# A change to a kernel

A Trainium2 kernel in Tile. Each change is traced through the code before it is run; then its result is given, and at the end why.

## The inputs

From the reference program:

~~~python
D_MODEL = 1024
BATCH = 1
SEQ = 512
DEPTH = 1
SSM_WIDTH = D_MODEL
SSM_GROUP = 16
SSM_GROUPS = SSM_WIDTH // SSM_GROUP
SSM_STATE = 64
SSM_CHUNK = 128
DT_MIN = 1e-3
DT_MAX = 1e-1
HEAD_DIM = 64
HEADS_PER_GROUP = D_MODEL // 128
DILATED_GROUPS = ((128, 1), (512, 4), (2048, 16))
N_DIL = len(DILATED_GROUPS)
ATTN_WIDTH = HEADS_PER_GROUP * HEAD_DIM
QKV_WIDTH = N_DIL * ATTN_WIDTH
ROPE_DIM = HEAD_DIM // 4
ROPE_THETA = 500000.0
Q_BLOCK = 128
NEG_INF = -1e30
EPS = 1e-6
SPLITS = (SSM_WIDTH, SSM_WIDTH, QKV_WIDTH, QKV_WIDTH, QKV_WIDTH, ATTN_WIDTH, D_MODEL, D_MODEL)
IN_WIDTH = sum(SPLITS)
kernel_name = "hybrid_s5_dilated_attn_gated_block"
~~~

## The kernel

This version passes the check below. Parts that the changes do not touch are left out, as marked.

~~~python
import math
from contextlib import ExitStack, nullcontext
import numpy as np
import concourse.bass as bass
import concourse.tile as tile
from concourse import mybir
from concourse.masks import make_identity
from concourse._compat import with_exitstack
F32 = mybir.dt.float32
F32R = mybir.dt.float32r
I32 = mybir.dt.int32
AF = mybir.ActivationFunctionType
ALU = mybir.AluOpType
AX = mybir.AxisListType
PSUM = bass.MemoryType.PSUM
DRAM = bass.MemoryType.DRAM
P = 128
D = 1024
S = 512
KT = D // P
NB = S // P
G = 64
N = 64
Q = 16
T = 8
C = S // T
NJ = 8
NI = C // NJ
HD = 64
NP = 4
NG = 3
U0, ZS0, Q0, K0, V0, ZA0, RS0, RA0 = 0, 1024, 2048, 3584, 5120, 6656, 7168, 8192
EPS = 1e-6
BIG = 1e30
MAGIC = 12582912.0
# ... lines 36 to 38 left out
GELU_C = 0.7978845608028654
# ... lines 40 to 43 left out
PI_LO = float(np.nextafter(np.float32(math.pi), np.float32(0)))
INV_FREQ = [float(np.float32(np.float64(500000.0) ** np.float64(np.float32(-2.0 * i / 16.0)))) for i in range(8)]
@with_exitstack
def tile_hybrid_block(ctx: ExitStack, tc: tile.TileContext, x, positions, norm_w, w_in, lam_re, lam_im,
# ... lines 48 to 50 left out
    act, dve, pool, sp = nc.scalar, nc.vector, nc.gpsimd, nc.sync
    last = [None]
    in_order = [False]
    def follow():
        return tc.issue_after(last[0].ins) if in_order[0] else nullcontext()
    class pe:
        @staticmethod
        def matmul(*a, **k):
            with follow():
                last[0] = nc.tensor.matmul(*a, **k)
        @staticmethod
        def transpose(*a, **k):
            with follow():
                last[0] = nc.tensor.transpose(*a, **k)
    dbg = dbg or {}
    cst = ctx.enter_context(tc.tile_pool(name="cst", bufs=1))
    wp = ctx.enter_context(tc.tile_pool(name="wp", bufs=3))
    big = ctx.enter_context(tc.tile_pool(name="big", bufs=1))
    tmp = ctx.enter_context(tc.tile_pool(name="tmp", bufs=6))
    sml = ctx.enter_context(tc.tile_pool(name="sml", bufs=2))
    dram = ctx.enter_context(tc.tile_pool(name="dram", bufs=1, space=DRAM))
    psum = ctx.enter_context(tc.tile_pool(name="psum", bufs=1, space=PSUM))
    deal = {"p": [0, 1, 2], "g": [3, 4, 5, 6, 7]}
    dealt = {"p": 0, "g": 0}
    def ps_tile(kind, name):
        tags = deal[kind]
        dealt[kind] += 1
        return psum.tile([P, 512], F32, name=name, tag="b%d" % tags[dealt[kind] % len(tags)])
    scr_t = big.tile([P, 4096], F32, name="scr", tag="s4")
    scr_o = [0]
    def scr(shape, dtype=F32):
        n = int(np.prod(shape[1:]))
        o = scr_o[0]
        scr_o[0] += n
        assert scr_o[0] <= 4096
        v = scr_t[0:shape[0], o:o + n]
        if len(shape) == 3:
            v = v.rearrange("p (a b) -> p a b", b=shape[2])
        elif len(shape) == 4:
            v = v.rearrange("p (a b c) -> p a b c", b=shape[2], c=shape[3])
        return v if dtype == F32 else v.bitcast(dtype)
    def bank(name):
        return ps_tile("g", name)
    def pj_tile():
        return ps_tile("p", "pj")
    def t2k(name, dtype=F32):
        return tmp.tile([P, 512], dtype, name=name, tag="t2k")
    def split(hi, lo, src, scale=1.0, lo_eng=None):
        e = lo_eng or dve
        act.activation(hi, src, AF.Copy, scale=scale)
        if scale == 1.0:
            e.tensor_tensor(lo, src, hi.bitcast(F32), op=ALU.subtract)
        else:
            e.scalar_tensor_tensor(lo, src, scale, hi.bitcast(F32), op0=ALU.mult, op1=ALU.subtract)
    def rsqrt(y, v, shape, ta, tb, iters=3):
        dve.tensor_scalar(ta.bitcast(I32), v.bitcast(I32), 1, None, op0=ALU.logical_shift_right)
        dve.tensor_scalar(y.bitcast(I32), ta.bitcast(I32), -1.0, float(0x5F3759DF), op0=ALU.mult, op1=ALU.add)
        for _ in range(iters):
            dve.tensor_tensor(ta, y, y, op=ALU.mult)
            dve.scalar_tensor_tensor(tb, ta, -0.5, v, op0=ALU.mult, op1=ALU.mult)
            dve.scalar_tensor_tensor(y, tb, 1.5, y, op0=ALU.add, op1=ALU.mult)
    def rsqrt_pair(y, v, h, ta, tb, iters=3):
        dve.tensor_scalar(ta.bitcast(I32), v.bitcast(I32), 1, None, op0=ALU.logical_shift_right)
        dve.tensor_scalar(y.bitcast(I32), ta.bitcast(I32), -1.0, float(0x5F3759DF), op0=ALU.mult, op1=ALU.add)
        dve.tensor_scalar(h, v, -0.5, None, op0=ALU.mult)
        cols = [slice(i, i + 1) for i in range(2)]
        for _ in range(iters):
            for c in cols:
                dve.tensor_scalar(tb[:, c], y[:, c], y[:, c], h[:, c], op0=ALU.mult, op1=ALU.mult)
            for c in cols:
                dve.scalar_tensor_tensor(y[:, c], tb[:, c], 1.5, y[:, c], op0=ALU.add, op1=ALU.mult)
    def mm3(o, lh, ll, rh, rl, first, last):
        pe.matmul(o, lh, rh, start=first, stop=False, skip_group_check=True)
        pe.matmul(o, lh, rl, start=False, stop=False, skip_group_check=True)
        pe.matmul(o, ll, rh, start=False, stop=last, skip_group_check=True)
    plan, loaded, look = [], [], 2
    n_ra = 2
    def call(at, i):
        for n, f in at:
            if n == i:
                f()
    def section(w, k0, k1, *cols):
        return [w[0][k0 * P:k1 * P, c:c + n] for c, n in cols]
    def cm_spec(w, c0, kts=KT):
        return (section(w, 0, kts, (c0, P)), kts, P)
    def tok_spec(w, *cols):
        return [(section(w, 4 * h, 4 * h + 4, *cols), 4, 256) for h in range(2)]
    def wide_spec(w, *cols):
        return [(section(w, 2 * h, 2 * h + 2, *cols), 2, 512) for h in range(4)]
# ... lines 140 to 152 left out
    def head(base, g, hp):
        return (base + g * 512 + hp * P, P)
# ... lines 155 to 169 left out
    def prefetch(n):
        while len(loaded) < min(n, len(plan)):
            loaded.append(load_w(len(loaded)))
    def get_w():
        i = taken[0]
        taken[0] += 1
        prefetch(i + 1 + look)
        return loaded[i]
    raws_in = {}
    last_act = [None]
    def fetch_w(i, raw=None):
        srcs, kts, cols = plan[i]
        if raw is None:
            raw = wp.tile([P, kts, cols], F32, name="w_raw", tag="w_raw", bufs=2)
        w = cols // len(srcs)
        for n, s in enumerate(srcs):
            sp.dma_start(raw[:, :, n * w:(n + 1) * w], s.rearrange("(k p) c -> p k c", p=P))
        raws_in[i] = raw
    def queued_after(ins):
        return tc.issue_after(ins) if ins else nullcontext()
    def load_w(i, hi_behind=None, lo_behind=None):
        if i not in raws_in:
            fetch_w(i)
        raw = raws_in.pop(i)
        _, kts, cols = plan[i]
        hi = wp.tile([P, kts, cols], F32R, name="w_hi", tag="w_hi")
        lo = wp.tile([P, kts, cols], F32R, name="w_lo", tag="w_lo")
        with queued_after(hi_behind):
            last_act[0] = act.activation(hi, raw, AF.Copy).ins
        with queued_after(lo_behind):
            dve.tensor_tensor(lo, raw, hi.bitcast(F32), op=ALU.subtract)
        return hi, lo
    def cm_unit(rh, rl, kts=KT, ps=None, at=()):
        hi, lo = get_w()
        if ps is None:
            ps = pj_tile()
        for k in range(kts):
            if k % 2 == 0:
                call(at, k // 2)
            mm3(ps, hi[:, k], lo[:, k], rh[:, k], rl[:, k], k == 0, k == kts - 1)
        return ps
    ident = cst.tile([P, P], F32, name="ident")
    make_identity(nc, ident)
    nw8 = big.tile([KT, P], F32, name="nw8", tag="s7a")
    act.dma_start(nw8, norm_w[0].rearrange("(k p) -> k p", p=P))
# ... lines 215 to 220 left out
    nwc = cst.tile([P, KT], F32, name="nwc")
    wcol = cst.tile([P, NG, 2], F32, name="wcol")
    room = cst.tile([P, 80], F32, name="room")
    pool.memset(room[:, 0:1], 0.0)
    hT_hi = cst.tile([P, KT, S], F32R, name="hT_hi")
    hT_lo = cst.tile([P, KT, S], F32R, name="hT_lo")
    nps = bank("nps")
    pe.transpose(nps[:, 0:KT], nw8, ident[:KT, :KT])
    dve.tensor_copy(nwc, nps[:, 0:KT])
    warm = bank("warm")
    with tc.issue_after(last[0].ins):
        for i in range(48):
            pe.transpose(warm[:, 128 * (i % 4):128 * (i % 4) + 128], ident, ident)
    x_all = big.tile([P, NB, D], F32, name="x_all", tag="s3")
    x_t = [x_all[:, r] for r in range(NB)]
    xv = x[0].rearrange("(i r) d -> r i d", r=NB)
    w_early = big.tile([P, 4, KT, P], F32, name="w_early", tag="s2")
    for r in range(NB):
        sp.dma_start(x_t[r], xv[r])
        if r in (1, 2):
            fetch_w(r - 1)
# ... lines 242 to 249 left out
    junk = big.tile([P, D], F32, name="junk", tag="s6a")
    def square(r):
        with queued_after(last_act[0]):
            last_act[0] = act.activation(junk, x_t[r], AF.Square, accum_out=ss[:, r:r + 1]).ins
# ... lines 254 to 258 left out
    for h in range(2):
        w = slice(2 * h, 2 * h + 2)
        if h == 0:
            dve.tensor_scalar(ms[:, 0:1], ss[:, 0:1], 1.0 / D, EPS, op0=ALU.mult, op1=ALU.add)
# ... lines 263 to 268 left out
        if h == 0:
            loaded.append(load_w(0, last_act[0], scaled))
        lo_done = scaled
        banks = [bank("hps") for _ in range(4)]
        for kk in range(KT):
            ps = banks[kk % 4][:, 256 * (kk // 4):256 * (kk // 4) + 256]
            for r in range(2):
                pe.transpose(ps[:, r * P:(r + 1) * P], x_t[2 * h + r][:, kk * P:(kk + 1) * P], ident)
        for kk in range(KT):
            t, w = slice(256 * h, 256 * h + 256), nwc[:, kk:kk + 1]
            src = banks[kk % 4][:, 256 * (kk // 4):256 * (kk // 4) + 256]
            with queued_after(last_act[0]):
                last_act[0] = hi_done = act.activation(hT_hi[:, kk, t], src, AF.Copy, scale=w).ins
            with queued_after(lo_done):
                lo_done = dve.scalar_tensor_tensor(hT_lo[:, kk, t], src, w, hT_hi[:, kk, t].bitcast(F32),
                                                   op0=ALU.mult, op1=ALU.subtract).ins
        if h == 0:
            loaded.append(load_w(1, last_act[0], lo_done))
            square(2)
            loaded.append(load_w(2, last_act[0], lo_done))
            square(3)
    if "hT" in dbg:
        sp.dma_start(dbg["hT"], hT_hi.bitcast(F32).rearrange("p k s -> p (k s)"))
    ud = dram.tile([8, Q, 8, T, C], F32, name="ud")
    def load_u(j, Uj=None):
        if Uj is None:
            Uj = t2k("Uj")
        sp.dma_start(Uj, ud[j].rearrange("q g s c -> s q g c"))
        return Uj.rearrange("p (g c) -> p g c", g=8)
    coefs = [None]
    def coef(dst, p0, a1, a2, n0, n1, t, eng):
        n, ng = n1 - n0, dst.shape[1]
        sh = [P, ng, n, Q]
        gs = slice(p0, p0 + ng)
        ar = AT[:, 0, gs, n0:n1].unsqueeze(3).broadcast_to(sh)
        ai = AT[:, 1, gs, n0:n1].unsqueeze(3).broadcast_to(sh)
        tv = t[:, 0:ng * n * Q].rearrange("p (g k q) -> p g k q", g=ng, k=n)
        dve.tensor_tensor(dst, a1.unsqueeze(2).broadcast_to(sh), ar, op=ALU.mult)
        eng.tensor_tensor(tv, a2.unsqueeze(2).broadcast_to(sh), ai, op=ALU.mult)
        coefs[0] = dve.tensor_tensor(dst, dst, tv, op=ALU.add).ins
    copied = []
    def u_unit(j, at=(), ps=None):
        if ps is None:
            ps = cm_unit(hT_hi, hT_lo, at=at)
        uT = t2k("uT")
        copied.append(act.copy(uT.rearrange("p (h r i j) -> p r j i h", h=2, r=4, i=NI),
                               ps.rearrange("p (r j i h) -> p r j i h", r=4, h=2, i=NI)).ins)
        sp.dma_start(ud[j].rearrange("q g s c -> g q (s c)"), uT)
    def w_unit(j):
        ba = ab[j % 2][:, 0:8 * T * Q].rearrange("p (a g k q) -> p a g k q", a=2, g=4, k=T)
        p4 = slice(4 * j, 4 * j + 4)
        for a in range(2):
            coef(ba[:, a], 4 * j, BB[:, 1 + a, p4], BB[:, a, p4], 1, T + 1, ab[2][:, 512 * a:], dve)
        W = big.tile([P, 8, P], F32, name="W", tag=("s6a", "s6b")[j % 2])
        for h in range(2):
            ps = bank("wps")
            for g in range(4):
                pe.transpose(ps[:, g * P:(g + 1) * P], ba[:, h, g].rearrange("p k q -> p (k q)"), ident)
            act.copy(W[:, 4 * h:4 * h + 4].rearrange("p g n -> p (g n)"), ps)
        return W
    sza = cst.tile([P, NP, S], F32, name="sza")
    early = {}
    Xs = Xsv = None
    W0, K0B, V0B, Y0 = 16, 49, 74, 88
    def x_unit(j, W):
        Uj = early.pop(j) if j in early else load_u(j)
        ps = bank("xps")
        pv = ps.rearrange("p (a g c) -> p a g c", a=2, g=4)
        for g in range(4):
            for a in range(2):
                for h in range(2):
                    pe.matmul(pv[64 * h:64 * h + 64, a, g, :], W[:, 4 * a + g, 64 * h:64 * h + 64], Uj[:, 2 * g + h, :],
                              start=True, stop=True, skip_group_check=True)
        for a in range(2):
            act.copy(Xsv[:, a, 4 * j:4 * j + 4, NJ:C], pv[:, a, :, 0:C - NJ])
            act.copy(Xsv[:, a, 4 * j:4 * j + 4, 0:NJ], pv[:, a, :, C - NJ:C])
    for i in range(3):
        fetch_w(3 + i, w_early[:, 1 + i])
    first = [(get_w(), pj_tile()) for _ in range(3)]
    for h in range(2):
        t = slice(256 * h, 256 * h + 256)
        for i, ((hi, lo), ps) in enumerate(first):
            passes = [(k, n) for k in range(KT) for n in (0, 2, 1)]
            if h == 0 and i:
                passes = [(k, n) for k in range(KT) for n in (0, 1)] + [(k, 2) for k in range(KT)]
            for m, (k, n) in enumerate(passes):
                pe.matmul(ps[:, t], (hi, hi, lo)[n][:, k], (hT_hi, hT_lo, hT_hi)[n][:, k, t], start=m == 0,
                          stop=m == len(passes) - 1, skip_group_check=True)
    for j in range(3):
        u_unit(j, ps=first[j][1])
# ... lines 359 to 379 left out
    def sincos(sn, cs, ang, shape, pfx, new=None):
# ... lines 381 to 388 left out
        with queued_after(copied[0]):
            act.activation(sn, r, AF.Sin)
            act.activation(cs, r, AF.Sin, scale=0.5)
        dve.scalar_tensor_tensor(cs, cs, -2.0, cs, op0=ALU.mult, op1=ALU.mult)
        dve.tensor_scalar(cs, cs, 1.0, None, op0=ALU.add)
# ... lines 394 to 406 left out
    pw = big.tile([G, 2, 9, N], F32, name="pw", tag="s7a")
# ... lines 408 to 426 left out
    tq = big.tile([G, 2, 4, N], F32, name="tq", tag="s7b")
    for n in (1, 2, 4):
        br_ = pw[:, 0:1, n - 1:n, :].broadcast_to([G, 2, n, N])
        bi_ = pw[:, 1:2, n - 1:n, :].broadcast_to([G, 2, n, N])
        a = pw[:, :, 0:n, :]
        o = pw[:, :, n:2 * n, :]
# ... lines 433 to 435 left out
        dve.tensor_tensor(o[:, 1], o[:, 1], tq[:, 0, 0:n], op=ALU.add)
    in_order[0] = True
    H = G // 2
    AT = cst.tile([P, 2, H, 9], F32, name="AT")
    fT = cst.tile([P, 2, H], F32, name="fT")
    pool.memset(AT[:, 0, :, 8:9], 1.0)
    pool.memset(AT[:, 1, :, 8:9], 0.0)
    idg = ident[:G, :G].rearrange("p (m two) -> p two m", two=2)
    A4 = cst.tile([P, 2, 2, H], F32, name="A4")
    dd = big.tile([P, 4096], F32, name="dd", tag="s1")
    D1 = dd[:, 0:1024].rearrange("p (a g q) -> p a g q", a=2, g=H)
    BB = dd[:, 2560:4096].rearrange("p (a g q) -> p a g q", a=3, g=H)
    bv = [b[0].rearrange("(m two) n q -> two n m q", two=2) for b in (b_re, b_im)]
    for h in range(2):
        for a in range(2):
            sp.dma_start(D1[64 * h:64 * h + 64, a], bv[a][h])
    nca = 8 * 9 * Q
    abt = big.tile([P, 4096], F32, name="ab", tag="s5")
    ab = [abt[:, i * nca:(i + 1) * nca] for i in range(3)]
    fr, fi = (fT[:, i:i + 1, :].unsqueeze(3).broadcast_to([P, 2, H, Q]) for i in range(2))
    tb = ab[0][:, 0:1024].rearrange("p (a g q) -> p a g q", a=2, g=H)
    def f_turn():
        pf = bank("ftp")
        for i in range(2):
            for h in range(2):
                pe.matmul(pf[64 * h:64 * h + 64, i * H:(i + 1) * H], pw[:, i, 8], idg[:, h], start=True, stop=True,
                          skip_group_check=True)
        act.copy(fT.rearrange("p a g -> p (a g)"), pf[:, 0:2 * H])
        pool.tensor_tensor(tb, D1, fi, op=ALU.mult)
        dve.tensor_tensor(BB[:, 1:3], D1, fr, op=ALU.mult)
        dve.tensor_tensor(BB[:, 2], BB[:, 2], tb[:, 0], op=ALU.add)
        dve.tensor_tensor(BB[:, 1], BB[:, 1], tb[:, 1], op=ALU.subtract)
        act.activation(BB[:, 0], BB[:, 2], AF.Copy, scale=-1.0)
    def a_turn():
        ps = bank("atp")
        for i in range(2):
            for k in range(8):
                for h in range(2):
                    o = i * 8 * H + (7 - k) * H
                    pe.matmul(ps[64 * h:64 * h + 64, o:o + H], pw[:, i, k], idg[:, h], start=True, stop=True,
                              skip_group_check=True)
        for i in range(2):
            act.copy(AT[:, i, :, 0:8], ps[:, i * 8 * H:(i + 1) * 8 * H].rearrange("p (k g) -> p g k", k=8))
# ... lines 479 to 484 left out
    def wx(j):
        if j < 8:
            Ws[j] = w_unit(j)
            if j not in early:
                early[j] = load_u(j)
        if j > 0:
            x_unit(j - 1, Ws.pop(j - 1))
    gd = dram.tile([2, KT, P, S], F32, name="gd")
    def gate_tile():
        return tmp.tile([P, 512], F32, name="th", tag="th", bufs=2)
    def silu2(dst, ps):
        th = gate_tile()
        act.activation(th, ps, AF.Tanh, scale=0.5)
        dve.scalar_tensor_tensor(dst, th, 1.0, ps, op0=ALU.add, op1=ALU.mult)
    def za_unit(c, at=()):
        ps = cm_unit(hT_hi, hT_lo, at=at)
        silu2(sza[:, c], ps)
    def zs_unit(c, at=()):
        ps = cm_unit(hT_hi, hT_lo, at=at)
        z = t2k("z")
        silu2(z, ps)
        sp.dma_start(gd[0, c], z)
    def rs_unit(c, at=()):
        ps = cm_unit(hT_hi, hT_lo, at=at)
        th = gate_tile()
        act.activation(th, ps, AF.Tanh, scale=0.5)
        sp.dma_start(gd[1, c], th)
    rad = dram.tile([KT, P, S], F32, name="rad")
    def ra_unit(c, at=()):
        ps = cm_unit(hT_hi, hT_lo, at=at)
        th = gate_tile() if c <= n_ra else t2k("th")
        act.activation(th, ps, AF.Tanh, scale=0.5)
        sp.dma_start(rad[c], th)
    colt = scr([P, P])
    pool.iota(colt, pattern=[[1, 4], [4, 32]], base=0, channel_multiplier=0, allow_small_or_imprecise_dtypes=True)
    rowt = scr([P, 1])
    jk = scr([P, P])
    dve.tensor_tensor_reduce(jk, colt, ident, 1.0, 0.0, ALU.mult, ALU.add, rowt)
    maskA = cst.tile([P, 2, P], F32, name="maskA")
    dve.tensor_scalar(maskA[:, 0], colt, rowt, BIG, op0=ALU.is_lt, op1=ALU.mult)
    dve.tensor_scalar(maskA[:, 1], colt, rowt, BIG, op0=ALU.is_gt, op1=ALU.mult)
    maskB = cst.tile([P, 2, P], F32, name="maskB")
    dli = scr([P, P], I32)
    dlf = scr([P, P])
    pool.iota(dli, pattern=[[1, P]], base=128, channel_multiplier=-1)
    dve.tensor_copy(dlf, dli)
    dve.tensor_scalar(maskB[:, 0], dlf, 128.0, BIG, op0=ALU.is_gt, op1=ALU.mult)
# ... lines 532 to 551 left out
    def v0_unit(hp, V, at=()):
        ps = cm_unit(hT_hi, hT_lo, at=at)
        vt = t2k("vt")
        act.copy(vt.rearrange("p (b r j) -> p r b j", r=4, b=4), ps.rearrange("p (r b j) -> p r b j", r=4, b=4))
        def finish():
            pt = bank("vtp")
            for b in range(NB):
                pe.transpose(pt[:, b * P:(b + 1) * P], vt[:, b * P:(b + 1) * P], ident)
            act.copy(V[:, 0].rearrange("p b c -> p (b c)"), pt)
        return finish
    def v_granule(hp, V, at=()):
        pss = tok_granule(at)
        for b in range(2):
            act.copy(V[:, 1:3, 2 * b:2 * b + 2], pss[b].rearrange("p (r g c) -> p g r c", r=2, g=2))
    def new_v():
        return big.tile([P, NG, NB, P], F32, name="V", tag="s6a")
    scn = big.tile([P, 4096], F32, name="scn", tag="s3")
    A4x = scn[:, 0:1024].rearrange("p (o a m) -> p o a m", o=2, a=2)
    tas = [scn[:, 1024 * i:1024 * i + 1024].rearrange("p (o a m) -> p o a m", o=2, a=2) for i in (1, 2)]
    E = scn[:, 3072:3584].rearrange("p (a m) -> p a m", a=2)
# ... lines 572 to 574 left out
    H = G // 2
    def scan_tables():
        dve.tensor_copy(A4x.rearrange("p o a m -> p (o a) m").rearrange("p x (g j) -> p (x g) j", j=NJ),
                        A4.rearrange("p o a g -> p (o a g)").unsqueeze(2).broadcast_to([P, 4 * H, NJ]))
        for k in range(3):
            re, im = (A4[:, 0, 0], A4[:, 1, 0]) if k == 0 else (pwx[:, k - 1, 0], pwx[:, k - 1, 1])
# ... lines 581 to 589 left out
    def step(dst, prev, x):
        ta = tas[n_ta[0] % 2]
        n_ta[0] += 1
        sh = [P, 2, 2 * H, NJ]
        dve.tensor_tensor(ta.rearrange("p o a (g j) -> p o (a g) j", j=NJ),
                          prev.rearrange("p a g j -> p (a g) j").unsqueeze(1).broadcast_to(sh),
                          A4x.rearrange("p o a (g j) -> p o (a g) j", j=NJ), op=ALU.mult)
        tv = ta.rearrange("p o a (g j) -> p o a g j", j=NJ)
        dve.tensor_tensor(dst, x, tv[:, :, 0], op=ALU.add)
        dve.tensor_tensor(dst, dst, tv[:, :, 1], op=ALU.add)
    Ev = E.rearrange("p a (g j) -> p a g j", j=NJ)
    def run_end(i):
        step(Ev, Xs[:, :, :, 1] if i == 1 else Ev, Xs[:, :, :, (i + 1) % NI])
    def run_carry(j):
        t = tas[0][:, :, :, 0:H]
        dve.tensor_tensor(t, Ev[:, :, :, j - 1].unsqueeze(1).broadcast_to([P, 2, 2, H]), A64, op=ALU.mult)
        cur = Ev[:, :, :, j]
        for i in range(2):
            dve.tensor_tensor(cur, cur, t[:, :, i], op=ALU.add)
    def run_first():
        S0 = Xs[:, :, :, 0]
        dve.tensor_copy(S0[:, :, :, 1:NJ], Ev[:, :, :, 0:NJ - 1])
        dve.memset(S0[:, :, :, 0:1], 0.0)
    def tables_last():
        with tc.issue_after(coefs[0]):
            scan_tables()
    scan_work = [tables_last]
    scan_work += [lambda i=i: run_end(i) for i in range(1, NI)]
    scan_work += [lambda j=j: run_carry(j) for j in range(1, NJ)]
    scan_work += [run_first]
    scan_work += [lambda i=i: step(Xs[:, :, :, i], Xs[:, :, :, i - 1], Xs[:, :, :, i]) for i in range(1, NI)]
    V = new_v()
    fin = []
    def filler(kind, c, at):
        if kind == "v0":
            fin.append(v0_unit(0, V, at))
        elif kind == "v":
            v_granule(0, V, at)
        else:
            {"u": u_unit, "za": za_unit, "zs": zs_unit, "rs": rs_unit, "ra": ra_unit}[kind](c, at=at)
    Mb = [dd[:, o:o + 1024].rearrange("p (g k) -> p g k", g=8) for o in (0, 1024, 2048)]
    idp = ident.rearrange("p (m two q) -> p two m q", two=2, q=Q)
    def ca_load(j):
        cn = sml.tile([P, P], F32, name="cn")
        rows = slice(j * P, (j + 1) * P)
        sp.dma_start(cn[:, 0:64], c_re[0].rearrange("g p n -> (g p) n")[rows])
        sp.dma_start(cn[:, 64:128], c_im[0].rearrange("g p n -> (g p) n")[rows])
        dg = sml.tile([Q, 8, Q], F32, name="dg", bufs=3)
        sp.dma_start(dg.rearrange("q g p -> q (g p)"), d_skip[0:1, rows].to_broadcast([Q, P]))
        pool.tensor_tensor(dg, dg, ident[0:Q, 0:Q].unsqueeze(1).broadcast_to([Q, 8, Q]), op=ALU.mult)
        cns[j], dgs[j] = cn, dg
    def ca_turn(j):
        cn = cns.pop(j)
        ps = bank("cps")
        for i in range(2):
            a = 1 - i
            for h in range(2):
                pe.matmul(ps[64 * h:64 * h + 64, 64 * i:64 * i + 64], cn[:, 64 * a:64 * a + 64], idp[:, h],
                          start=True, stop=True, skip_group_check=True)
        p3 = sml.tile([P, 3, 4, Q], F32, name="p3")
        p3f = p3.rearrange("p a g q -> p (a g q)")
        act.copy(p3f[:, 0:64], ps[:, 64:128])
        act.activation(p3f[:, 64:192], ps[:, 0:128], AF.Copy, scale=-1.0)
        p3s[j] = p3
    def ca_coef(j):
        p3 = p3s.pop(j)
        ca = ab[j % 3].rearrange("p (a g k q) -> p a g k q", a=2, g=4, k=9)
        for a in range(2):
            coef(ca[:, a], 4 * j, p3[:, a], p3[:, a + 1], 0, 9, abt[:, 3 * nca:], dve)
        cas[j] = ca
    def m_unit(j, ca, dg):
        kt = big.tile([Q, 8, T, Q], F32, name="kt", tag=("s7a", "s7b")[j % 2])
        ps = [bank("kps") for _ in range(2)]
        for c in range(2):
            for m in range(4):
                for h in range(2):
                    sl = slice(64 * h, 64 * h + 64)
                    pe.matmul(ps[h][32 * m:32 * m + Q, 0:P], BB[sl, 1 + c, 4 * j + m, :], ca[sl, c, m, 1:9, :],
                              start=c == 0, stop=c == 1, skip_group_check=True, tile_position=(64 * h, 32 * m))
        for m in range(4):
            for h in range(2):
                act.copy(kt[:, 2 * m + h].rearrange("q k p -> q (k p)"), ps[h][32 * m:32 * m + Q, 0:P])
        pool.tensor_tensor(kt[:, :, T - 1, :], kt[:, :, T - 1, :], dg, op=ALU.add)
        M = Mb[j % 3]
        for t in range(T):
            pool.dma_start(M[Q * t:Q * t + Q, :, 0:P - Q * t], kt[:, :, t:].rearrange("q g k p -> q g (k p)"))
        return M
    def y_unit(j, ca, M, Uj):
        ysb = t2k("ysb").rearrange("c (t m) -> c t m", t=4)
        ps = [bank("yps") for _ in range(2)]
        def o(m, h, f):
            return ps[h][64 - 64 * f:128 - 64 * f, m * C:(m + 1) * C]
        for m in range(4):
            for h in range(2):
                for f in range(2):
                    pe.matmul(o(m, h, f), Uj[:, 2 * m + h, :], M[:, 2 * m + h, 64 * f:64 * f + 64], start=m == 0, stop=False,
                              skip_group_check=True)
        for m in range(4):
            for a in range(2):
                for f in range(2):
                    for h in range(2):
                        sl = slice(64 * h, 64 * h + 64)
                        pe.matmul(o(m, h, f), Xsv[sl, a, 4 * j + m], ca[sl, a, m, 4 * f:4 * f + 4, :], start=False,
                                  stop=a == 1, skip_group_check=True)
        yv = ysb.rearrange("c t (m two q) -> c two m t q", two=2, q=Q)
        for h in range(2):
            act.copy(yv[:, h], ps[h][:, 0:256].rearrange("c (m t q) -> c m t q", m=4, t=4))
        return ysb
    def g_unit(j, ysb, gT_hi, gT_lo):
        yT = bank("yT")
        for r in range(NB):
            pe.transpose(yT[:, r * P:(r + 1) * P], ysb[:, NB - 1 - r], ident)
        yv = yT.rearrange("p (r h i j) -> p r j i h", h=2, r=4, i=NI)
        s = t2k("gs")
        sv = s.rearrange("p (r j i h) -> p r j i h", r=4, h=2, i=NI)
        act.copy(sv, yv)
        q = t2k("gq")
        act.activation(q, s, AF.Square, scale=math.sqrt(0.044715))
        dve.scalar_tensor_tensor(q, q, 1.0, s, op0=ALU.add, op1=ALU.mult)
        act.activation(q, q, AF.Tanh, scale=GELU_C)
        dve.scalar_tensor_tensor(q, q, 1.0, s, op0=ALU.add, op1=ALU.mult)
        split(gT_hi[:, j], gT_lo[:, j], q, scale=0.5)
    cns, p3s, cas, dgs, Ms, Us, ysbs = {}, {}, {}, {}, {}, {}, {}
    uss = big.tile([P, 2 * 512], F32, name="uss", tag="s6b")
    def make_m(j):
        Ms[j] = m_unit(j, cas[j], dgs.pop(j))
    def load_us(j):
        Us[j] = load_u(j, uss[:, 512 * (j % 2):512 * (j % 2) + 512])
    def clear_m():
        for M in Mb:
            pool.memset(M, 0.0)
    gTs = []
    def y_turn(j):
        if j == 0:
            gTs.append(big.tile([P, KT, S], F32R, name="gT_hi", tag="s3"))
            gTs.append(big.tile([P, KT, S], F32R, name="gT_lo", tag="s4"))
        g_unit(j, ysbs.pop(j), *gTs)
    def chunk(j):
        if j > 0:
            y_turn(j - 1)
        if j + 3 < 8:
            ca_turn(j + 3)
        ysbs[j] = y_unit(j, cas[j], Ms.pop(j), Us.pop(j))
        if j + 3 < 8:
            ca_coef(j + 3)
        if j + 2 < 8:
            make_m(j + 2)
            load_us(j + 2)
        if j + 4 < 8:
            ca_load(j + 4)
    def scanning(i, n):
        for f in scan_work[i * len(scan_work) // n:(i + 1) * len(scan_work) // n]:
            f()
    def begin_x():
        nonlocal Xs, Xsv
        Xs = big.tile([P, 2, G // 2, NI, NJ], F32, name="Xs", tag="s2")
        Xsv = Xs.rearrange("p a g i j -> p a g (i j)")
    events = [(3, begin_x), (6, lambda: early.update({3: load_u(3, sza[:, 3])})), (8, f_turn), (10, a_turn)]
    events += [(W0 + 3 * j, lambda j=j: wx(j)) for j in range(8)] + [(W0 + 23, lambda: wx(8))]
    for j in range(3):
        events += [(W0 + 12 + 3 * j, lambda j=j: ca_load(j)), (W0 + 16 + 3 * j, lambda j=j: ca_turn(j)),
                   (W0 + 25, lambda j=j: ca_coef(j))]
    events += [(W0 + 24, clear_m), (K0B, lambda: make_m(0)), (K0B, lambda: make_m(1)), (K0B, lambda: ca_load(3))]
    events += [(W0 + 26 + 4 * i, lambda i=i: scanning(i, 11)) for i in range(11)]
    events += [(V0B, lambda: fin.pop()()), (Y0 - 10, lambda: load_us(0)), (Y0 - 10, lambda: load_us(1))]
    events += [(Y0 + (11 * j + 1) // 3, lambda j=j: chunk(j)) for j in range(8)] + [(Y0 + 28, lambda: y_turn(7))]
    events = sorted(enumerate(events), key=lambda e: (e[1][0], e[0]))
    events = [e for _, e in events]
    b0 = 0
    for kind, c in [("u", j) for j in range(3, 8)] + order:
        n = 8 if kind == "v" else 4
        filler(kind, c, [(b - b0, f) for b, f in events if b0 <= b < b0 + n])
        b0 += n
    for b, f in events:
        assert b < b0
    gT_hi, gT_lo = gTs
    if "gT" in dbg:
        sp.dma_start(dbg["gT"], gT_hi.bitcast(F32).rearrange("p k s -> p (k s)"))
    def wide_granule(th, tl, at=()):
        pss = [pj_tile() for _ in range(NB)]
        for kq in range(4):
            hi, lo = get_w()
            for r in range(NB):
                call(at, 4 * kq + r)
                for k in range(2):
                    kk = 2 * kq + k
                    mm3(pss[r], th[:, kk, r * P:(r + 1) * P], tl[:, kk, r * P:(r + 1) * P], hi[:, k], lo[:, k],
                        kk == 0, kk == KT - 1)
        return pss
    def new_raw(i):
        return big.tile([P, NB, 256], F32, name="qraw", tag=("s7a", "s7b")[i])
    def qk_norm(gs, raws, sq):
        n = 4 * len(gs)
        v = sml.tile([P, 32], F32, name="qv", bufs=1)[:, 0:NB * n]
        rstd = sml.tile([P, 32], F32, name="qrstd", bufs=1)[:, 0:NB * n]
        qa = sml.tile([P, 32], F32, name="qa", bufs=1)[:, 0:NB * n]
        qb = sml.tile([P, 32], F32, name="qb", bufs=1)[:, 0:NB * n]
# ... lines 787 to 789 left out
        for i, (g, raw) in enumerate(zip(gs, raws)):
            rv = raw.rearrange("p r (h d) -> p r h d", h=4)
            dve.tensor_tensor(rv, rv, rs[:, :, 4 * i:4 * i + 4].unsqueeze(3).broadcast_to([P, NB, 4, HD]), op=ALU.mult)
            t1 = sml.tile([P, NB * 2, 2, 16], F32, name="rt1", bufs=1)
            t2 = sml.tile([P, NB * 2, 2, 16], F32, name="rt2", bufs=1)
            rh = raw.rearrange("p r (a h d) -> p (r a) h d", a=2, h=2)
            cv = tC[:, g].rearrange("p r a d -> p (r a) d").unsqueeze(2)
            sv = tS[:, g].rearrange("p r a d -> p (r a) d").unsqueeze(2)
            dve.tensor_tensor(t1, rh[:, :, :, 0:16], cv.broadcast_to([P, NB * 2, 2, 16]), op=ALU.mult)
            dve.tensor_tensor(t2[:, :, :, 0:8], rh[:, :, :, 8:16],
                               sv[:, :, :, 0:8].broadcast_to([P, NB * 2, 2, 8]), op=ALU.mult)
            dve.tensor_tensor(t2[:, :, :, 8:16], rh[:, :, :, 0:8],
                               sv[:, :, :, 8:16].broadcast_to([P, NB * 2, 2, 8]), op=ALU.mult)
            dve.tensor_tensor(rh[:, :, :, 0:16], t1, t2, op=ALU.add)
    def qk_turn(g, raw, QT, KA, KB, turned=(0, 1)):
        for a in turned:
            ps = bank("qtp")
            pn = ps.rearrange("p (b r j) -> p r b j", r=4, b=4)
            for r in range(NB):
                o = pn[:, r] if g == 0 else ps[:, r * P:(r + 1) * P]
                pe.transpose(o, raw[:, r, a * P:(a + 1) * P], ident)
            if a == 0 or g == 0:
                parts = [(slice(0, P), QT[0][:, g], QT[1][:, g]) if a == 0 else (slice(0, P), KA[0], KA[1])]
            else:
                parts = [(slice(64 * h, 64 * h + 64), KB[0][64 * h:64 * h + 64, g - 1, h],
                          KB[1][64 * h:64 * h + 64, g - 1, h]) for h in range(2)]
            for sl, hi, lo in parts:
                w = wcol[sl, g, a:a + 1]
                act.activation(hi, ps[sl], AF.Copy, scale=w)
                dve.scalar_tensor_tensor(lo, ps[sl], w, hi.bitcast(F32), op0=ALU.mult, op1=ALU.subtract)
    def squares(sq, src):
        n = src.shape[1]
        s = t2k("qsq")
        act.activation(s[:, 0:n], src, AF.Square)
        sv = s[:, 0:n]
        sv = sv.rearrange("p (h d) -> p h d", d=HD) if len(sq.shape) == 2 else sv.rearrange("p (r h d) -> p r h d", r=2, d=HD)
        dve.tensor_reduce(sq, sv, AX.X, ALU.add)
    def qk_first(at=()):
        pss = wide_granule(hT_hi, hT_lo, at)
        raws = [new_raw(0), new_raw(1)]
        sq = sml.tile([P, NB, 8], F32, name="ssq")
        for r in range(NB):
            for i in range(2):
                act.copy(raws[i][:, r], pss[r][:, 256 * i:256 * i + 256])
            squares(sq[:, r], pss[r])
        qk_norm((0, 1), raws, sq)
        return raws
    def qk_second(at):
        pss = wide_granule(hT_hi, hT_lo, at)
        raw = new_raw(0)
        V = new_v()
        sq = sml.tile([P, NB, 8], F32, name="ssq")[:, :, 0:4]
        for r in range(NB):
            act.copy(raw[:, r], pss[r][:, 0:256])
            squares(sq[:, r], pss[r][:, 0:256])
            act.copy(V[:, 1:3, r], pss[r][:, 256:512].rearrange("p (g c) -> p g c", g=2))
        qk_norm((2,), [raw], sq)
        return raw, V
    def qk_third():
        pss = tok_granule()
        raw = ptb[:, 0:2].rearrange("p a (b c) -> p (a b) c", c=256)
        sq = sml.tile([P, NB, 8], F32, name="ssq")[:, :, 0:4]
        for b in range(2):
            act.copy(raw[:, 2 * b:2 * b + 2].rearrange("p r c -> p (r c)"), pss[b])
            squares(sq[:, 2 * b:2 * b + 2], pss[b])
        qk_norm((2,), [raw], sq)
        return raw
    Pts, sts = {}, {}
    def soft(hp, h, kind, b, src):
        n0 = P if kind == 0 and b == 0 else 0
        st = sts[hp]
        o = Pts[hp][:, h, kind, b, n0:256]
        nm = st[:, kind, 0, h, b:b + 1]
        dve.tensor_tensor_reduce(o, src[:, n0:256], (maskA_f, maskB_f)[kind][:, n0:256], 1.0, 3.0e38,
                                 ALU.add, ALU.min, nm)
        act.activation(o, o, AF.Exp, bias=nm, scale=-1.0, accum_out=st[:, kind, 1, h, b:b + 1])
    def new_scores(hp):
        if hp not in Pts:
            Pts[hp] = big.tile([P, 2, 2, NB, 256], F32, name="Pt", tag="s3")
            sts[hp] = sml.tile([P, 2, 2, 2, NB], F32, name="st")
    def dilated(hp, bs, QT, KA, KB):
        new_scores(hp)
        pss = {}
        for b in bs:
            cb = slice(b * P, (b + 1) * P)
            pss[b] = bank("sps")
            pv = pss[b].rearrange("p (h g k) -> p h g k", h=2, g=2)
            for g in range(2):
                mm3(pv[:, :, g], QT[0][:, 1 + g, cb], QT[1][:, 1 + g, cb], KB[0][:, g, :, cb], KB[1][:, g, :, cb],
                    True, True)
        for b in bs:
            for h in range(2):
                soft(hp, h, 1, b, pss[b][:, h * 256:(h + 1) * 256])
    def local(hp, QT, KA, KB):
        new_scores(hp)
        pss = [[bank("sps") for _ in range(2)] for _ in range(2)]
        for b in range(NB):
            bb, i = b // 2, b % 2
            cb = slice(b * P, (b + 1) * P)
            ks = slice(max(b - 1, 0) * P, (b + 1) * P)
            cols = slice(i * 256 + (P if b == 0 else 0), (i + 1) * 256)
            for n, (x_, y_) in enumerate(((0, 0), (0, 1), (1, 0))):
                for h in range(2):
                    po = slice(64 * h, 64 * h + 64)
                    pe.matmul(pss[bb][h][:, cols], QT[x_][po, 0, cb], KA[y_][po, ks], start=n == 0, stop=n == 2,
                              skip_group_check=True)
        for bb in range(2):
            for h in range(2):
                for i in range(2):
                    soft(hp, h, 0, 2 * bb + i, pss[bb][h][:, i * 256:(i + 1) * 256])
    def settle(hp):
        Pt, st = Pts[hp], sts[hp]
        sw = sml.tile([P, 2, 2, NB], F32, name="sw")
# ... lines 903 to 905 left out
        d = sml.tile([P, 2, 2, NB], F32, name="sd")
        nm = sml.tile([P, 2, NB], F32, name="snm")
        f = sml.tile([P, 2, 2, NB], F32, name="sf")
        lt = sml.tile([P, 2, NB], F32, name="slt")
# ... lines 910 to 917 left out
        dve.tensor_tensor(d, d, lt.unsqueeze(1).broadcast_to([P, 2, 2, NB]), op=ALU.mult)
        fb = sml.tile([P, 2, NB], F32, name="sfb")
# ... lines 920 to 950 left out
    def values(hp):
        V = Vs.pop(hp)
# ... lines 953 to 977 left out
    def room_of(shape, dtype=F32):
        n = int(np.prod(shape[1:]))
        v = rt[:, used[0]:used[0] + n]
        used[0] += n
        if len(shape) == 3:
            v = v.rearrange("p (a b) -> p a b", b=shape[2])
        return v if dtype == F32 else v.bitcast(dtype)
# ... lines 985 to 1004 left out
    def turn_wcol():
        wps = bank("wcp")
        pe.transpose(wps[:, 0:2 * NG], wq, ident[:2 * NG, :2 * NG])
        for a in range(2):
            dve.tensor_scalar(wcol[:, :, a], wps[:, a * NG:a * NG + NG], (-0.125, 1.0)[a], None, op0=ALU.mult)
        pool.memset(wcol[0:16], 1.0)
        pool.memset(wcol[64:80], 1.0)
    tC = cst.tile([P, NG, NB, 2, 16], F32, name="tC")
    tS = cst.tile([P, NG, NB, 2, 16], F32, name="tS")
# ... lines 1014 to 1022 left out
    yT_hi = big.tile([P, KT, S], F32R, name="yT_hi", tag="s1")
    yT_lo = big.tile([P, KT, S], F32R, name="yT_lo", tag="s2")
# ... lines 1025 to 1030 left out
        ps = cm_unit(gT_hi, gT_lo, at=[(2, turn_wcol)] if c == 1 else ())
        th = t2k("gth")
        act.activation(th, ps, AF.Tanh, scale=0.5)
        dve.scalar_tensor_tensor(th, th, 1.0, z, op0=ALU.add, op1=ALU.mult)
        split(yT_hi[:, c], yT_lo[:, c], th, scale=0.25)
    m1 = big.tile([P, KT, S], F32, name="m1", tag="s5")
# ... lines 1037 to 1039 left out
        ps = cm_unit(yT_hi, yT_lo)
# ... lines 1041 to 1043 left out
    qkp = [big.tile([P, 4096], F32R, name="qkp", tag=t) for t in ("s1", "s2")]
    QT = [t[:, 0:1536].rearrange("p (g s) -> p g s", g=NG) for t in qkp]
    KA = [t[:, 1536:2048] for t in qkp]
    KB = [t[:, 2048:4096].rearrange("p (g h s) -> p g h s", g=2, h=2) for t in qkp]
# ... lines 1048 to 1054 left out
    QK = (QT, KA, KB)
    ptb = big.tile([P, 4, 512], F32, name="ptb", tag="s6b")
    PT = [ptb[:, i] for i in range(4)]
    aT = big.tile([P, 2, NP, S], F32R, name="aT", tag="s4")
    dealt["g"] = -1
    def skip_bank():
        dealt["g"] += 1
# ... lines 1062 to 1064 left out
    def turn(hp, g, a):
        return lambda: qk_turn(g, (raws[0], raws[1], raw)[g], *QK, turned=(a,))
    ra_unit(n_ra, [(3, turn(0, 0, 0)), (3, turn(0, 0, 1))])
    def scoring(hp, n, fin):
        return [(n, turn(hp, 2, 0)), (n, turn(hp, 2, 1)), (n, fin),
                (n + 3, lambda: dilated(hp, (0, 1), *QK)), (n + 4, lambda: dilated(hp, (2, 3), *QK)),
                (n + 7, lambda: local(hp, *QK)), (n + 7, lambda: settle(hp))]
    def scoring_first(n):
        return [(0, turn(0, 1, 0)), (0, turn(0, 1, 1)), (n, lambda: local(0, *QK)), (n + 2, turn(0, 2, 0)),
                (n + 2, turn(0, 2, 1)), (n + 2, skip_bank), (n + 5, lambda: dilated(0, (0, 1), *QK)),
                (n + 6, lambda: dilated(0, (2, 3), *QK)), (n + 6, lambda: settle(0))]
    def turning(hp, n):
        return [(n + i, lambda kind=kind, bb=bb: p_turn(hp, kind, bb))
                for i, (kind, bb) in enumerate(((0, 0), (0, 1), (1, 0), (1, 1)))]
# ... lines 1079 to 1098 left out
    mT_hi = big.tile([P, KT, S], F32R, name="mT_hi", tag="s1")
    mT_lo = big.tile([P, KT, S], F32R, name="mT_lo", tag="s2")
# ... lines 1101 to 1119 left out
    xr = big.tile([P, NB, D], F32, name="xr", tag="s3")
# ... lines 1121 to 1129 left out
_INS = ["x", "positions", "norm_w", "w_in", "lam_re", "lam_im", "log_dt", "b_re", "b_im", "c_re", "c_im",
        "d_skip", "w_glu", "q_norm_w", "k_norm_w", "w_ssm_out", "w_attn_out", "w_o"]
_OUTS = [((1, 512, 1024), "float32")]
def kernel(**inputs):
# ... lines 1134 to 1140 left out
    for name in _INS:
        a = _np.ascontiguousarray(inputs[name])
        arrays[f"in_{name}_dram"] = a
        args.append(nc.dram_tensor(f"in_{name}_dram", a.shape, _mybir.dt.from_np(a.dtype), kind="ExternalInput").ap())
    for i, (shape, dtype) in enumerate(_OUTS):
        dt = _mybir.dt.from_np(_np.dtype(dtype))
        args.append(nc.dram_tensor(f"out_{i}_dram", shape, dt, kind="ExternalOutput").ap())
# ... lines 1148 to 1153 left out
~~~

## The check

Each version is built for the chip and then run in the instruction-level simulator with its race detector on. The run must end, and the outputs must be finite and agree with the reference within bounds. A version can fail by a data race, a semaphore race, a deadlock, NaN or inf, wrong values, a read of memory that it has not written, or a refusal by the build. The simulator fills memory that was never written with NaN and refuses most reads of bytes that still belong to an earlier tile. Tile gives a tile its slot at its first write; tiles of one tag take their slots in the order in which the code first writes them, while other ready work may be reordered; a deadlock over slots is found when the kernel is built. The race detector takes semaphore waits and drains, with what follows from them, as order. Queue order serves between TensorE's matmuls and transposes, except in the row-tile case below; on another engine it does not order a compute instruction's write after an earlier compute instruction's read, whatever the distance. It also counts as data races, when nothing orders them, two engines on one PSUM bank and 32-partition quadrant, reads included; two matmuls from different row tiles of one tiling mode into one bank and quadrant; and two Pool instructions in which different Q7 cores both read or both write the same 16 partitions, the cores being counted from each operand's start partition. A wait on an engine's compute instruction covers its earlier compute instructions. Most reads of SBUF or PSUM bytes last written under another tensor's name are refused, padding included.

## Change 1, to the kernel above

~~~diff
--- before.py
+++ after.py
@@ -329,7 +329,7 @@
     sza = cst.tile([P, NP, S], F32, name="sza")
     early = {}
     Xs = Xsv = None
-    W0, K0B, V0B, Y0 = 16, 49, 74, 88
+    W0, K0B, V0B, Y0 = 16, 49, 74, 91
     def x_unit(j, W):
         Uj = early.pop(j) if j in early else load_u(j)
         ps = bank("xps")
@@ -634,46 +634,73 @@
         rows = slice(j * P, (j + 1) * P)
         sp.dma_start(cn[:, 0:64], c_re[0].rearrange("g p n -> (g p) n")[rows])
         sp.dma_start(cn[:, 64:128], c_im[0].rearrange("g p n -> (g p) n")[rows])
-        dg = sml.tile([Q, 8, Q], F32, name="dg", bufs=3)
-        sp.dma_start(dg.rearrange("q g p -> q (g p)"), d_skip[0:1, rows].to_broadcast([Q, P]))
-        pool.tensor_tensor(dg, dg, ident[0:Q, 0:Q].unsqueeze(1).broadcast_to([Q, 8, Q]), op=ALU.mult)
-        cns[j], dgs[j] = cn, dg
-    def ca_turn(j):
-        cn = cns.pop(j)
+        cns[j] = cn
+    dgs = cst.tile([P, 8, 2, Q], F32, name="dgs")
+    kd = dram.tile([4, 2, 2, P, 2 * P], F32, name="kd")
+    def diagonals():
+        dv = d_skip[0].rearrange("(j m c) -> m j c", m=4, c=2 * Q)
+        for m in range(4):
+            sp.dma_start(dgs[32 * m:32 * m + 32].rearrange("q j h p -> q j (h p)"),
+                         dv[m:m + 1].to_broadcast([32, 8, 2 * Q]))
+        dq = sml.tile([P, Q], F32, name="dq", bufs=1)
+        pool.tensor_tensor(dq, ident[:, Q:32], ident[:, 32 + Q:64], op=ALU.add)
+        for m in (2, 3):
+            pool.tensor_tensor(dq, dq, ident[:, 32 * m + Q:32 * m + 32], op=ALU.add)
+        dq = dq.unsqueeze(1).broadcast_to([P, 16, Q])
+        flat = dgs.rearrange("q j h p -> q (j h) p")
+        pool.tensor_tensor(flat, flat, dq, op=ALU.mult)
+        zt = t2k("zt")
+        pool.memset(zt[:, 0:P], 0.0)
+        for i in range(4):
+            sp.dma_start(kd[i, :, :, :, P:2 * P].rearrange("i h r c -> r (i h) c"),
+                         zt[:, 0:P].unsqueeze(1).broadcast_to([P, 4, P]))
+    def ca_turn(*js):
         ps = bank("cps")
-        for i in range(2):
-            a = 1 - i
-            for h in range(2):
-                pe.matmul(ps[64 * h:64 * h + 64, 64 * i:64 * i + 64], cn[:, 64 * a:64 * a + 64], idp[:, h],
-                          start=True, stop=True, skip_group_check=True)
-        p3 = sml.tile([P, 3, 4, Q], F32, name="p3")
-        p3f = p3.rearrange("p a g q -> p (a g q)")
-        act.copy(p3f[:, 0:64], ps[:, 64:128])
-        act.activation(p3f[:, 64:192], ps[:, 0:128], AF.Copy, scale=-1.0)
-        p3s[j] = p3
+        for n, j in enumerate(js):
+            cn = cns.pop(j)
+            for i in range(2):
+                a = 1 - i
+                for h in range(2):
+                    o = 128 * n + 64 * i
+                    pe.matmul(ps[64 * h:64 * h + 64, o:o + 64], cn[:, 64 * a:64 * a + 64], idp[:, h],
+                              start=True, stop=True, skip_group_check=True)
+        for n, j in enumerate(js):
+            p3 = sml.tile([P, 3, 4, Q], F32, name="p3")
+            p3f = p3.rearrange("p a g q -> p (a g q)")
+            act.copy(p3f[:, 0:64], ps[:, 128 * n + 64:128 * n + 128])
+            act.activation(p3f[:, 64:192], ps[:, 128 * n:128 * n + 128], AF.Copy, scale=-1.0)
+            p3s[j] = p3
     def ca_coef(j):
         p3 = p3s.pop(j)
-        ca = ab[j % 3].rearrange("p (a g k q) -> p a g k q", a=2, g=4, k=9)
+        ca = (ab[j % 4] if j % 4 < 3 else cax[0]).rearrange("p (a g k q) -> p a g k q", a=2, g=4, k=9)
         for a in range(2):
             coef(ca[:, a], 4 * j, p3[:, a], p3[:, a + 1], 0, 9, abt[:, 3 * nca:], dve)
         cas[j] = ca
-    def m_unit(j, ca, dg):
-        kt = big.tile([Q, 8, T, Q], F32, name="kt", tag=("s7a", "s7b")[j % 2])
+    def make_m(i):
+        js = (2 * i, 2 * i + 1)
+        kt = big.tile([P, 2, 2, P], F32, name="kt", tag="s7b")
         ps = [bank("kps") for _ in range(2)]
-        for c in range(2):
-            for m in range(4):
-                for h in range(2):
-                    sl = slice(64 * h, 64 * h + 64)
-                    pe.matmul(ps[h][32 * m:32 * m + Q, 0:P], BB[sl, 1 + c, 4 * j + m, :], ca[sl, c, m, 1:9, :],
-                              start=c == 0, stop=c == 1, skip_group_check=True, tile_position=(64 * h, 32 * m))
-        for m in range(4):
-            for h in range(2):
-                act.copy(kt[:, 2 * m + h].rearrange("q k p -> q (k p)"), ps[h][32 * m:32 * m + Q, 0:P])
-        pool.tensor_tensor(kt[:, :, T - 1, :], kt[:, :, T - 1, :], dg, op=ALU.add)
-        M = Mb[j % 3]
-        for t in range(T):
-            pool.dma_start(M[Q * t:Q * t + Q, :, 0:P - Q * t], kt[:, :, t:].rearrange("q g k p -> q g (k p)"))
-        return M
+        BBf = BB.rearrange("p a g q -> p (a g q)")
+        for n, j in enumerate(js):
+            for c in range(2):
+                for m in range(4):
+                    for h in range(2):
+                        sl = slice(64 * h, 64 * h + 64)
+                        o = ((1 + c) * H + 4 * j + m - 1) * Q
+                        pe.matmul(ps[h][32 * m:32 * m + 32, P * n:P * n + P], BBf[sl, o:o + 32],
+                                  cas[j][sl, c, m, 1:9, :], start=c == 0, stop=c == 1, skip_group_check=True,
+                                  tile_position=(64 * h, 32 * m))
+        for h in range(2):
+            act.copy(kt[:, :, h], ps[h][:, 0:2 * P].rearrange("r (n c) -> r n c", n=2))
+        last_block = kt.rearrange("r n h c -> r (n h) c")[:, :, P - Q:P]
+        pool.tensor_tensor(last_block, last_block, dgs[:, 2 * i:2 * i + 2].rearrange("r n h p -> r (n h) p"), op=ALU.add)
+        sp.dma_start(kd[i, :, :, :, 0:P].rearrange("n h r c -> r (n h) c"), kt.rearrange("r n h c -> r (n h) c"))
+        for n, j in enumerate(js):
+            M = Mb[j % 3]
+            o = kd[i, n].rearrange("h (m q) c -> q (h m) c", m=4)
+            for t in range(T):
+                sp.dma_start(M[Q * t:Q * t + Q], o[Q:32, :, Q * t:Q * t + P])
+            Ms[j] = M
     def y_unit(j, ca, M, Uj):
         ysb = t2k("ysb").rearrange("c (t m) -> c t m", t=4)
         ps = [bank("yps") for _ in range(2)]
@@ -682,7 +709,7 @@
         for m in range(4):
             for h in range(2):
                 for f in range(2):
-                    pe.matmul(o(m, h, f), Uj[:, 2 * m + h, :], M[:, 2 * m + h, 64 * f:64 * f + 64], start=m == 0, stop=False,
+                    pe.matmul(o(m, h, f), Uj[:, 2 * m + h, :], M[:, 4 * h + m, 64 * f:64 * f + 64], start=m == 0, stop=False,
                               skip_group_check=True)
         for m in range(4):
             for a in range(2):
@@ -695,7 +722,7 @@
         for h in range(2):
             act.copy(yv[:, h], ps[h][:, 0:256].rearrange("c (m t q) -> c m t q", m=4, t=4))
         return ysb
-    def g_unit(j, ysb, gT_hi, gT_lo):
+    def g_turn(ysb):
         yT = bank("yT")
         for r in range(NB):
             pe.transpose(yT[:, r * P:(r + 1) * P], ysb[:, NB - 1 - r], ident)
@@ -703,40 +730,46 @@
         s = t2k("gs")
         sv = s.rearrange("p (r j i h) -> p r j i h", r=4, h=2, i=NI)
         act.copy(sv, yv)
+        return s
+    def gelu(j, s, gT_hi, gT_lo):
         q = t2k("gq")
         act.activation(q, s, AF.Square, scale=math.sqrt(0.044715))
         dve.scalar_tensor_tensor(q, q, 1.0, s, op0=ALU.add, op1=ALU.mult)
         act.activation(q, q, AF.Tanh, scale=GELU_C)
         dve.scalar_tensor_tensor(q, q, 1.0, s, op0=ALU.add, op1=ALU.mult)
         split(gT_hi[:, j], gT_lo[:, j], q, scale=0.5)
-    cns, p3s, cas, dgs, Ms, Us, ysbs = {}, {}, {}, {}, {}, {}, {}
+    cns, p3s, cas, Ms, Us, ysbs = {}, {}, {}, {}, {}, {}
+    cax = []
     uss = big.tile([P, 2 * 512], F32, name="uss", tag="s6b")
-    def make_m(j):
-        Ms[j] = m_unit(j, cas[j], dgs.pop(j))
     def load_us(j):
         Us[j] = load_u(j, uss[:, 512 * (j % 2):512 * (j % 2) + 512])
-    def clear_m():
-        for M in Mb:
-            pool.memset(M, 0.0)
     gTs = []
-    def y_turn(j):
-        if j == 0:
+    def y_turn(i):
+        if i == 0:
             gTs.append(big.tile([P, KT, S], F32R, name="gT_hi", tag="s3"))
             gTs.append(big.tile([P, KT, S], F32R, name="gT_lo", tag="s4"))
-        g_unit(j, ysbs.pop(j), *gTs)
-    def chunk(j):
-        if j > 0:
-            y_turn(j - 1)
-        if j + 3 < 8:
-            ca_turn(j + 3)
-        ysbs[j] = y_unit(j, cas[j], Ms.pop(j), Us.pop(j))
-        if j + 3 < 8:
-            ca_coef(j + 3)
-        if j + 2 < 8:
-            make_m(j + 2)
-            load_us(j + 2)
-        if j + 4 < 8:
-            ca_load(j + 4)
+        return [(j, g_turn(ysbs.pop(j))) for j in (2 * i, 2 * i + 1)]
+    def chunks(i):
+        js = (2 * i, 2 * i + 1)
+        turned = y_turn(i - 1) if i else []
+        if i < 2:
+            ca_turn(2 * i + 4, 2 * i + 5)
+        for j in js:
+            ysbs[j] = y_unit(j, cas[j], Ms.pop(j), Us.pop(j))
+        if i < 3:
+            make_m(i + 1)
+        for j, s in turned:
+            gelu(j, s, *gTs)
+        for j in js:
+            if j + 4 < 8:
+                ca_coef(j + 4)
+            if j + 2 < 8:
+                load_us(j + 2)
+            if j + 6 < 8:
+                ca_load(j + 6)
+    def chunks_end():
+        for j, s in y_turn(3):
+            gelu(j, s, *gTs)
     def scanning(i, n):
         for f in scan_work[i * len(scan_work) // n:(i + 1) * len(scan_work) // n]:
             f()
@@ -746,13 +779,15 @@
         Xsv = Xs.rearrange("p a g i j -> p a g (i j)")
     events = [(3, begin_x), (6, lambda: early.update({3: load_u(3, sza[:, 3])})), (8, f_turn), (10, a_turn)]
     events += [(W0 + 3 * j, lambda j=j: wx(j)) for j in range(8)] + [(W0 + 23, lambda: wx(8))]
-    for j in range(3):
-        events += [(W0 + 12 + 3 * j, lambda j=j: ca_load(j)), (W0 + 16 + 3 * j, lambda j=j: ca_turn(j)),
-                   (W0 + 25, lambda j=j: ca_coef(j))]
-    events += [(W0 + 24, clear_m), (K0B, lambda: make_m(0)), (K0B, lambda: make_m(1)), (K0B, lambda: ca_load(3))]
+    def states():
+        cax.append(big.tile([P, nca], F32, name="ca", tag="s7a"))
+    for j in range(4):
+        events += [(W0 + 12 + 3 * j, lambda j=j: ca_load(j)), (W0 + 25, lambda j=j: ca_coef(j))]
+    events += [(W0 + 19, lambda: ca_turn(0, 1)), (W0 + 24, lambda: ca_turn(2, 3)), (W0 + 24, states)]
+    events += [(W0 + 24, diagonals), (K0B, lambda: make_m(0)), (K0B, lambda: ca_load(4)), (K0B, lambda: ca_load(5))]
     events += [(W0 + 26 + 4 * i, lambda i=i: scanning(i, 11)) for i in range(11)]
     events += [(V0B, lambda: fin.pop()()), (Y0 - 10, lambda: load_us(0)), (Y0 - 10, lambda: load_us(1))]
-    events += [(Y0 + (11 * j + 1) // 3, lambda j=j: chunk(j)) for j in range(8)] + [(Y0 + 28, lambda: y_turn(7))]
+    events += [(Y0 + 7 * i, lambda i=i: chunks(i)) for i in range(4)] + [(Y0 + 26, chunks_end)]
     events = sorted(enumerate(events), key=lambda e: (e[1][0], e[0]))
     events = [e for _, e in events]
     b0 = 0
~~~

### Trace

**1. Hunks in order.**
- (a) `Y0` goes from 88 to 91.
- (b) `ca_load` loses `dg`. New: `dgs` [128,8,2,16] in cst, `kd` [4,2,2,128,256] in DRAM, and `diagonals` with `dq`, `zt` (tag t2k), Pool ops and SP DMAs.
- (c) `ca_turn(*js)` puts two j in one `cps` bank. Tags `cn` and `p3` have bufs 2.
- (d) `ca_coef` takes a fourth buffer `cax[0]` on tag s7a.
- (e) `make_m(i)` handles two j per call. `kt` [128,2,2,128] is on s7b. Banks `ps[h]` are used at columns `P*n`. `kd` is written, then read into `Mb[j % 3]`.
- (f) The `y_unit` index becomes `M[:, 4*h+m]`.
- (g) `g_unit` splits into `g_turn` and `gelu`. `clear_m` is removed.
- (h) `chunks(i)` and `chunks_end` replace `chunk`; t2k has bufs 6.
- (i) The events are rescheduled and `states` is added.

**2. Event order, W0=16.**
- `ca_load` runs at 28, 31, 34, 37.
- `ca_turn(0,1)` runs at 35.
- `wx(8)` runs at 39.
- At 40: `ca_turn(2,3)`, `states`, `diagonals`.
- At 41: `ca_coef(0..3)`.
- At 49: `make_m(0)`, `ca_load(4)`, `ca_load(5)`.
- `chunks` run at 91, 98, 105, 112, and `chunks_end` at 117.

The old last event was 88+28=116. `assert b < b0` needs b0 > 117. `order` is left out, but fillers step by 4 or 8, so b0 is a multiple of 4. It exceeded 116, so it is at least 120. Event 117 is called within the filler at 116 as index 1, and `cm_unit` calls indices 0..3.

**3. Slots of `cn` (2).** Does `ca_load(2)` at 34 deadlock? It needs the slot of cn0, which the matmuls of `ca_turn(0,1)` at 35 free. Those sit on PE behind the filler's matmuls. The filler's own weights were fetched earlier through `prefetch(i + 1 + look)`. Tile allocates at first write and may reorder other ready DMAs, and the next `cn` write is at 37. So there is no cycle. At 49, cn4 and cn5 take slots freed at 40. cn6 and cn7 load in `chunks(0)` after `ca_turn(4,5)`.

**4. Slots of `p3` (2).** p3 0 and 1 are written at 35. p3 2 and 3 are written at 40, before `ca_coef(0)` and `ca_coef(1)` at 41 release the first two. Can those coefs run first?
- `ca_coef(0)` writes `ab[0]`, last read by the PE transposes of `w_unit(6)` at 34.
- `ca_coef(1)` writes `ab[1]`, read by `w_unit(7)` at 37.
- Both precede 40 in PE order and need nothing from the copies at 40. The `cps` bank is held until then.

With ready work reorderable, this resolves. `tables_last` at 42 follows `coefs[0]` on DVE, which adds an edge and no cycle. Some build risk remains, since the order of writes on tags such as t2k could interlock.

**5. s7a, s7b, space.** `cax` is 1152 floats = 4608 B against a former `kt` of 8·8·16·4 = 4096 B, so s7a grows by 512 B. `dgs` adds 1024 B and `dq` 64 B. The three `dg` slots of 512 B each go. The net change is about zero, and the total cannot be formed. `cax` is last read by `y_unit(7)`, before `qraw` takes s7a. The earlier s7a tile `pw` is read in `a_turn` at 10.

**6. `ca` buffers.** j%4 selects ab0, ab1, ab2, cax. `ca_coef(4)` and `ca_coef(5)` in `chunks(0)` follow `y_unit(0)` and `y_unit(1)`. `make_m(1)` reads ca2 and ca3, made at 41. `make_m(2)` in `chunks(1)` reads ca4 and ca5, made in `chunks(0)`. The order is consistent.

**7. Diagonals.** `dq[p,c]` sums `ident[p, 32m+16+c]` over m, so it is 1 where p = 32m+16+c. `dgs[32m+q, j, h, p]` holds `d_skip[128j+32m+16h+p]`, which is group 2m+h. After the multiply, only rows 32m+16..32m+31 carry the diagonal. All Pool operands start at partition 0 and span 128 partitions, so each core keeps its own 16. The broadcasts of `d_skip` and `zt` sit on DMA sources, which is allowed.

**8. Stationary operand `BBf[sl, o:o+32]`.** For c=0, j=0, m=0, o = 31·16 = 496, which covers `BB[0,31]` and then `BB[1,0]`. All of `BB[:,0]` is written in `f_turn`. For c=1, j=7, m=3, o = (64+30)·16 = 1504, ending at 1536, the width of BB. The wanted block lands on output rows 32m+16..31. Rows 0..15 of each quadrant hold finite unused values.

**9. Accumulation in `ps[h]`.** Two groups, n=0 and n=1, share each bank and quadrant, and both use `start=c == 0`. The Trainium skill, page "PSUM — Partial Sum Buffer", states that a starting matmul clears the written-bits of the whole bank in its quadrants and leaves the data. Is the n=0 group still open when n=1 starts? The loops nest n, then c, so n=0 runs c=0 and c=1 for all m before n=1 begins. `in_order[0] = True` chains each matmul through `follow()`, and the same page says matmuls complete in program order. Each m has its own quadrant and each row tile h has its own bank. The copies read columns 0:256, fully written over 128 partitions. In `ca_turn` every matmul has `start=True, stop=True`.

**10. Round trip through `kd`.** Columns 0:128 come from `kt` and columns 128:256 from `zt`. `M[16t+q, 4h+m, c]` = `kd[.., 32m+16+q, 16t+c]`, with the highest column 112+127 = 239. This gives kt shifted by 16t with zeros after it, which is what the old copy plus `clear_m` produced. Every M byte is now rewritten, so the memsets and their waits are not needed. The `(h m)` merge has strides 32768 and 8192, and 4·8192 = 32768, so it is legal. `y_unit` pairs `Uj[:, 2m+h]` with `M[:, 4h+m]`, the same group. The Trainium skill, page "DMA: Bandwidth & Descriptors", says one queue does not order a DMA read after a DMA write. `kd` is a pool tile, so Tile places those waits from its tracked read-after-write dependencies, as it does for `ud`.

**11. Rotation `Mb[j % 3]`.**
- `make_m(0)` writes Mb0 and Mb1.
- `chunks(0)` reads both, then `make_m(1)` writes j=2 to Mb2 and j=3 to Mb0.
- `chunks(1)` reads those, then writes j=4 to Mb1 and j=5 to Mb2.
- `chunks(2)` then writes j=6 to Mb0 and j=7 to Mb1.

Each write follows the `y_unit` reads in code. Mb2 is `dd[2048:3072]` and BB is `dd[2560:4096]`, so they overlap on 2560:3072, which is `BB[:,0]`. Does that spoil step 8? `make_m(1)` writes Mb2 after its own matmuls. The only read reaching into `BB[:,0]` has o < 512, meaning c=0 and 4j+m=0, which occurs only in `make_m(0)` at 49. Those bytes are still intact then, because the removed `clear_m` no longer zeroes them. `w_unit`'s reads of `BB[:,0]` end at 37.

**12. t2k slots (6) in `chunks(1)`.** ysb0 and ysb1 are live on entry. gs0 and gs1 bring the count to 4, and ysb0 and ysb1 are freed after their transposes. ysb2 and ysb3 bring it back to 4, and gq takes a fifth. Filler tiles are short-lived. `gT_hi` on s3 needs `scn` released, and the scan ends at 42+40 = 82. `uss` halves are reloaded after their `y_unit` readers. `dealt["g"] = -1` resets the bank rotation later, so the changed bank count does not reach the attention part.

**13. Weighing.** No printed line gives a certain fault. The riskiest new access is the two groups per bank in `make_m`, closed by `for n, j in enumerate(js): for c in range(2)` under `follow()`. The next is the widened `BBf` read, closed by o=496 occurring only before Mb2 is written. The remaining risks are a slot cycle over `p3`, `cn` or t2k, a space refusal, and acceptance of the new DMA patterns. The version is expected to pass.

Verdict before the run: it passes the check (chance of passing: 68 in 100).

### Result

The version passed the check.

## Why change 1 passed

A near version read memory that it had not written, or went out of bounds:

~~~text
RuntimeError: Attempt to read data for psum tensor kps_1474 (id: 55) accessed memory that's potentially conflicting with
  - wps_1225 (line 78, id: 47)
~~~

From that version to this one (the hunks that bear on the fault; one other is left out):

~~~diff
--- before.py
+++ after.py
@@ -681,4 +681,5 @@
         kt = big.tile([P, 2, 2, P], F32, name="kt", tag="s7b")
         ps = [bank("kps") for _ in range(2)]
+        BBf = BB.rearrange("p a g q -> p (a g q)")
         for n, j in enumerate(js):
             for c in range(2):
@@ -686,5 +687,6 @@
                     for h in range(2):
                         sl = slice(64 * h, 64 * h + 64)
-                        pe.matmul(ps[h][32 * m:32 * m + Q, P * n:P * n + P], BB[sl, 1 + c, 4 * j + m, :],
+                        o = ((1 + c) * H + 4 * j + m - 1) * Q
+                        pe.matmul(ps[h][32 * m:32 * m + 32, P * n:P * n + P], BBf[sl, o:o + 32],
                                   cas[j][sl, c, m, 1:9, :], start=c == 0, stop=c == 1, skip_group_check=True,
                                   tile_position=(64 * h, 32 * m))
@@ -698,5 +700,5 @@
             o = kd[i, n].rearrange("h (m q) c -> q (h m) c", m=4)
             for t in range(T):
-                sp.dma_start(M[Q * t:Q * t + Q], o[0:Q, :, Q * t:Q * t + P])
+                sp.dma_start(M[Q * t:Q * t + Q], o[Q:32, :, Q * t:Q * t + P])
             Ms[j] = M
     def y_unit(j, ca, M, Uj):
~~~

The weakest place is the new evacuation in `make_m`: `act.copy(kt[:, :, h], ps[h][:, 0:2 * P]...)` reads all 128 partitions of each `kps` bank. The kernel before the change also wrote 16 rows per quadrant, but its copies read only `ps[h][32 * m:32 * m + Q, 0:P]`, exactly the rows written.

The deciding rule is the check's, and the message shows it: most reads of SBUF or PSUM bytes last written under another tensor's name are refused. The near version kept the output `ps[h][32 * m:32 * m + Q, ...]` under the wide copy. Rows 32m+16 to 32m+31 were never written as `kps_1474` and still belonged to `wps_1225`, a `bank("wps")` tile of `w_unit`. The message names the two tiles but not the instruction; the reader is likely that copy.

This version writes `ps[h][32 * m:32 * m + 32, ...]` from the 32-column operand `BBf[sl, o:o + 32]`, so four values of m cover 128 partitions and two values of n cover columns 0:256. The `- 1` in `o` keeps the last read at 1504:1536, the end of `BB`, and puts the wanted block in the upper 16 rows, which `o[Q:32, ...]` picks out.

Chip behaviour: not run. As printed, the near version's stale rows were dropped by `o[0:Q, ...]`.

The trace in hindsight. Steps 8 and 9 decided it: "fully written over 128 partitions" is the property the near version lacked, though the trace did not rank it among the risks. Step 11 closed the overlap of Mb2 with `BB[:, 0]`.

Step 5 is false in its growth and its net. Its 4096 B for the former `kt` is right, but "s7a grows by 512 B" is not: the tag is sized to its largest tile, and `pw` [64,2,9,64] on s7a already takes 2·9·64·4 = 4608 B, equal to `nca`·4, so s7a grows by 0. By the sizes that the step lists, the net is then 1024 + 64 - 1536 = -448 B, a saving and not "about zero".

Step 2 rested on the left-out `order`, steps 3 and 4 on reordering by the builder. The result settles, for build and simulator, the slot cycles over `cn`, `p3` and t2k, the space, and the new DMA patterns.

To carry over. When several narrow PSUM copies are merged into one copy over all 128 partitions, list the partitions and columns that the matmuls write under that tile's name and check that they cover the whole read, unused rows included.
